# A change to a kernel

A Trainium2 kernel in raw Bass. Each change is traced through the code before it is run; then its result is given, and at the end why.

## The inputs

From the reference program:

~~~python
D_MODEL = 1024
BATCH = 1
SEQ = 256
DEPTH = 1
N_META = 16
CONV_DIM = 512
CONV_WIDTH = 31
N_HEADS = 8
QK_NOPE_DIM = 64
QK_ROPE_DIM = 32
QK_HEAD_DIM = QK_NOPE_DIM + QK_ROPE_DIM
V_HEAD_DIM = 64
Q_LORA_RANK = 256
KV_LORA_RANK = 128
ROPE_THETA = 10000.0
Q_BLOCK = 128
N_BRANCHES = 2
N_EXPERTS = 32
TOP_K = 4
D_FF = 1024
SWIGLU_LIMIT = 7.0
SWIGLU_ALPHA = 1.702
MOE_BLOCK = 256
NORM_EPS = 1e-6
NEG_INF = -1e30
COLS_CONV = 2 * CONV_DIM
COLS_Q = Q_LORA_RANK
COLS_KV = KV_LORA_RANK + QK_ROPE_DIM
COLS_GATE = N_BRANCHES * D_MODEL
IN_COLS = COLS_CONV + COLS_Q + COLS_KV + COLS_GATE
SPLITS = (COLS_CONV, COLS_CONV + COLS_Q, COLS_CONV + COLS_Q + COLS_KV)
kernel_name = 'hybrid_meta_conv_mla_moe_layer'
_drawn_inputs = setup_inputs
def setup_inputs(seed: int = 0) -> dict:
    key = jax.random.key(seed)
    ks = jax.random.split(key, 32)
    f32 = jnp.float32
    def w(k, shape, fan_in):
        return jax.random.normal(k, shape, f32) * (fan_in ** -0.5)
    def gain(k, shape):
        return 1.0 + 0.02 * jax.random.normal(k, shape, f32)
    def bias(k, shape, s=0.02):
        return s * jax.random.normal(k, shape, f32)
    Dp = DEPTH
    return {
        'x': jax.random.normal(ks[0], (BATCH, SEQ, D_MODEL), f32),
        'meta_tokens': jax.random.normal(ks[1], (N_META, D_MODEL), f32),
        'attn_norm_w': gain(ks[2], (Dp, D_MODEL)),
        'w_in': w(ks[3], (Dp, D_MODEL, IN_COLS), D_MODEL),
        'conv_dw_w': w(ks[4], (Dp, CONV_WIDTH, CONV_DIM), CONV_WIDTH),
        'conv_dw_b': bias(ks[5], (Dp, CONV_DIM)),
        'conv_ln_w': gain(ks[6], (Dp, CONV_DIM)),
        'conv_ln_b': bias(ks[7], (Dp, CONV_DIM)),
        'conv_pw2_w': w(ks[8], (Dp, CONV_DIM, D_MODEL), CONV_DIM),
        'q_a_norm_w': gain(ks[9], (Dp, Q_LORA_RANK)),
        'w_q_b': w(ks[10], (Dp, Q_LORA_RANK, N_HEADS * QK_HEAD_DIM), Q_LORA_RANK),
        'kv_a_norm_w': gain(ks[11], (Dp, KV_LORA_RANK)),
        'w_kv_b': w(ks[12], (Dp, KV_LORA_RANK, N_HEADS * (QK_NOPE_DIM + V_HEAD_DIM)), KV_LORA_RANK),
        'q_norm_w': gain(ks[13], (Dp, QK_HEAD_DIM)),
        'k_norm_w': gain(ks[14], (Dp, QK_HEAD_DIM)),
        'w_o_mla': w(ks[15], (Dp, N_HEADS * V_HEAD_DIM, D_MODEL), N_HEADS * V_HEAD_DIM),
        'gate_b': bias(ks[16], (Dp, COLS_GATE)),
        'w_out': w(ks[17], (Dp, D_MODEL, D_MODEL), D_MODEL),
        'ffn_norm_w': gain(ks[18], (Dp, D_MODEL)),
        'router_w': w(ks[19], (Dp, D_MODEL, N_EXPERTS), D_MODEL),
        'router_b': bias(ks[20], (Dp, N_EXPERTS), 0.01),
        'w_gate_up': w(ks[21], (Dp, N_EXPERTS, D_MODEL, 2 * D_FF), D_MODEL),
        'b_gate_up': bias(ks[22], (Dp, N_EXPERTS, 2 * D_FF)),
        'w_down': w(ks[23], (Dp, N_EXPERTS, D_FF, D_MODEL), D_FF),
        'b_down': bias(ks[24], (Dp, N_EXPERTS, D_MODEL)),
    }
def setup_inputs(seed=0):
    import zlib
    import numpy as np
    out = dict(_drawn_inputs(seed))
    spreads = {}
    factors = {'kv_a_norm_w': 3.008,
     'q_norm_w': 4.393,
     'k_norm_w': 3.296,
     'gate_b': 3.162,
     'b_gate_up': 5.309,
     'b_down': 6.093}
    for name, (base, spread) in spreads.items():
        noise = np.random.default_rng([zlib.crc32(name.encode()), seed]).standard_normal(out[name].shape)
        drawn = base * np.exp(spread * noise) if base else spread * noise
        out[name] = __import__('jax').numpy.asarray(drawn.astype(out[name].dtype))
    for name, factor in factors.items():
        out[name] = (out[name] * factor).astype(out[name].dtype)
    return out
~~~

## The kernel

This version passes the check below. Parts that the changes do not touch are left out, as marked.

~~~python
from contextlib import ExitStack
import numpy as np
import concourse.bass as bass
from concourse import mybir
F32 = mybir.dt.float32
BF16 = mybir.dt.bfloat16
I32 = mybir.dt.int32
U32 = mybir.dt.uint32
ALU = mybir.AluOpType
ACT = mybir.ActivationFunctionType
AX_X = mybir.AxisListType.X
P = 128
D = 1024
KD = D // P
SEQ = 256
META = 16
L = SEQ + META
# ... lines 18 to 20 left out
PAD = TAPS - 1 - META
H = 8
NOPE, ROPE, VD = 64, 32, 64
HD = NOPE + ROPE
# ... lines 25 to 28 left out
COL_G = COL_KV + KVL + ROPE
# ... lines 30 to 33 left out
EXTRA = SEQ * TOPK // SLOTS
GC, GR = 4, 2
DC, DR = 2, 4
PER, RING10 = GC + DC, 10
ROUND = 5
SIDE = [0, 1, 0, 1, 2]
LIMIT, ALPHA = 7.0, 1.702
EPS = 1e-6
NEG = -1e30
SCALE = float(HD) ** -0.5
C_ID, C_ONE, C_TRI, C_MASK, C_IOTA, C_RK, C_RQ, C_SEL, C_END = 0, 128, 256, 384, 656, 913, 1009, 1073, 1105
R_ATTN, R_DWB, R_LNW, R_LNB, R_QA, R_KVA, R_GB, R_FFN, R_END = 0, 8, 12, 16, 20, 22, 23, 39, 47
def constants():
    c = np.zeros((P, C_END), np.float32)
    c[:, C_ID:C_ID + P] = np.eye(P)
    c[:, C_ONE:C_ONE + P] = 1.0
    c[:, C_TRI:C_TRI + P] = np.triu(np.ones((P, P)), 1)
    c[:, C_MASK + 144:C_MASK + 272] = np.triu(np.full((P, P), NEG), 1)
    c[:, C_IOTA:C_IOTA + 257] = np.arange(257)
# ... lines 53 to 59 stand in the diff
    return c
HN = [("hn", 2, 0), ("hn", 0, 0), ("hn", 0, 1), ("hn", 1, 0), ("hn", 1, 1)]
HN_ACT = ("hn", 0, 1)
HN_DVE = [job for job in HN if job != HN_ACT]
OUT_PARTS = [(0, 0, 512), (0, 512, 512), (1, 0, 512), (1, 512, 256), (1, 768, 256)]
def bank_plan():
# ... lines 66 to 70 left out
    for i, job in enumerate(HN):
        add(job, 1 + i, "hn_act" if job == HN_ACT else "hn_ready", 1 if job == HN_ACT else HN_DVE.index(job) + 1)
    add("ckv", 6, "squares", 1)
    add("kpe", 7, "kpe_ready", 1)
    add("par", 5, "par_ready", 1)
# ... lines 76 to 78 left out
    order += [(("kvb", t, c), "v_ready", 2 * t + c + 1) for t in range(3) for c in range(2)]
# ... lines 80 to 83 left out
    for i, (job, release, value) in enumerate(order):
# ... lines 85 to 137 left out
def layer(nc, a, out):
    plan, turns = bank_plan()
    ctx = ExitStack()
    with ctx:
# ... lines 142 to 147 left out
        psum = ctx.enter_context(nc.psum_tensor("psum", [P, 8, 512], F32))
        def words(at, n):
            return arena[:, at:at + n]
        def grid(at, x, y):
            return words(at, x * y).rearrange("p (x y) -> p x y", x=x)
# ... lines 153 to 160 left out
        at = A0
        hnT = grid(at, KD, L); at += KD * L
        qnT = grid(at, 2, SEQ); at += 2 * SEQ
        ckvn = words(at, L); at += L
        sqq = grid(at, 2, SEQ); at += 2 * SEQ
        sqk = words(at, L); at += L
        kpeT = words(at, L); at += L
# ... lines 168 to 170 left out
        xpos = grid(B0, 3, D)
        junk = words(B0 + 3072, D)
        head_sq = [words(B0, 3 * H * HD), words(B0 + 3 * H * HD, 2 * H * HD)]
        gT = grid(B0, 16, SEQ)
        hc = grid(B0 + 4096, CT, PAD + L)
        sqc = grid(B0 + 4096, CT, SEQ)
        half_mix = grid(B0 + 5248, 2, SEQ)
        lnsum = grid(B0 + 5760, 2, SEQ)
        rsb = words(B0 + 6272, L)
        rsb2 = words(B0 + 6272 + L, SEQ)
        at = B0 + 8192
        q = grid(at, 2, H * HD); at += 2 * H * HD
        kk = grid(at, 3, H * HD); at += 3 * H * HD
        v = grid(at, 3, H * VD); at += 3 * H * VD
        wqb = grid(at, 2, H * HD); at += 2 * H * HD
        wkvb = words(at, H * 128)
        rows = grid(B0 + 8192, 2, P)
        wout = [grid(B0 + 8192 + CHUNK * c, KD, 512) for c in range(2)]
        const = words(W0, C_END)
        at = W0 + C_END
        par = words(at, R_END); at += R_END
        dw = words(at, TAPS * CT); at += TAPS * CT
        small = words(at, 384); at += 384
        WB = at
        acc = grid(at, CT, SEQ); at += CT * SEQ
        qT = grid(at, H, SEQ); at += H * SEQ
# ... lines 197 to 206 stand in the diff
        mixT = grid(WB + 1024, KD, SEQ)
        h1 = grid(WB + 3072, 2, D)
        at = WB + 5248
        at += D
        biasgu = words(at, FF); at += FF
        ov_s = words(at, 320)
        rwt = grid(at, KD, E); at += KD * E
        ph_first = grid(at, 2, SLOTS); at += 2 * SLOTS
        tk = words(at, 512); at += 512
        def half_words(at):
            return words(at, 64).bitcast(BF16).rearrange("p (t s) -> p t s", t=2)
        wp = [grid(at, 2, P), grid(WB + 5248, 2, P), grid(at + 256, 2, P)]; at += 512
        ph = [half_words(at), half_words(WB + 5120), half_words(at + 64)]; at += 128
        pick = [words(at, 64), words(WB + 5184, 64), rwt[:, 0:2, :].rearrange("p k e -> p (k e)"),
                rwt[:, 2:4, :].rearrange("p k e -> p (k e)"), words(at + 64, 64)]; at += 128
        xe = [grid(at, KD, SLOTS), grid(WB + 5504, KD, SLOTS), grid(at + 512, KD, SLOTS)]; at += 1024
        sT = [grid(at, 2, P), grid(WB + 6016, 2, P), grid(at + 256, 2, P)]; at += 512
        fnw = words(at, KD); at += KD
# ... lines 225 to 227 left out
        xn3 = words(WB, 3072).bitcast(BF16).rearrange("p (t s d) -> p t s d", t=2, s=3)
        remains = xe[0].rearrange("p k s -> p (k s)").rearrange("p (b n) -> p b n", b=2)
        at = WB + 3072
        g_s = words(at, 512); at += 512
        aT = grid(at, 4, P); at += 512
# ... lines 233 to 237 left out
        ident, ones = const[:, C_ID:C_ID + P], const[:, C_ONE:C_ONE + P]
        tri, iota = const[:, C_TRI:C_TRI + P], const[:, C_IOTA:C_IOTA + 257]
        sel = const[:, C_SEL:C_SEL + E]
        def cols(i, n):
            return small[:, i:i + n]
        ssx, rsx, knc, qnc, knr, qnr, hs = cols(0, 3), cols(3, 3), cols(6, 1), cols(7, 1), cols(8, 32), cols(40, 32), \
            cols(72, 24)
        mx, nmx, psm, prs = cols(96, 2), cols(98, 2), cols(100, 2), cols(102, 2)
# ... lines 246 to 257 left out
        in_x = [sem(f"in_x{t}") for t in range(3)]
# ... lines 259 to 264 left out
        for name in ("cols_clear pads_clear zero_clear pa_ready par_ready hn_act xss_ready xroot_ready xs_ready hn_ready "
                     "squares kpe_ready lvar_ready lroot_ready lat_ready csig_ready convin_ready v_ready "
                     "kraw_ready qraw_ready ksq_ready qsq_ready khvar_ready khroot_ready qhvar_ready qhroot_ready k_ready q_ready "
                     "kT_ready qT_ready max_ready exp_ready prob_ready probT_ready gT_ready gates_ready oT_ready conv_step "
# ... lines 269 to 271 left out
                     "hi_ready remains_ready mid_ready split_ready cnt_ready gate_ready overflow_ready used built gathered "
                     "xe_half xe_ready turned sT_ready g_ready a_step sg_ready act_ready aT_done aT_ready y_ready scattered0 scattered "
                     "fin_act fin_dve stored").split():
            sem(name)
# ... lines 276 to 281 stand in the diff
        win_parts.update({("g", j): [(0, COL_G + 256 * j, 256)] for j in range(8)})
        piece_at = {name: (i % RING, 16 * sum(len(win_parts[pieces[k]]) for k in range(i % RING, i + 1, RING)))
                    for i, name in enumerate(pieces)}
        piece_used = {"kv": (S.kpe_ready, 1), "q": (S.squares, 2)}
# ... lines 286 to 289 left out
        def span(t):
            return META + P * (t + 1)
        def h1_rows(t, c):
            y = h1[:, t, c // 2 * 512:(c // 2 + 1) * 512].rearrange("p (q j) -> p j q", j=4)
# ... lines 294 to 303 stand in the diff
                    sp.wait_ge(*piece_used[pieces[i - RING]])
                src = w_in.rearrange("(k p) c -> p k c", p=P)
                for to, frm, n in win_parts[name]:
                    sp.dma_start(win[slot][:, :, to:to + n], src[:, :, frm:frm + n]).then_inc(in_win[slot], 16)
            for i in range(2):
                load_win(i)
            sp.dma_start(const[:, P:C_END], a["const"][:, P:C_END]).then_inc(in_const, 16)
            for i in range(2, 4):
                load_win(i)
            sp.dma_start(wkvb, a["w_kv_b"][0]).then_inc(in_wkvb, 16)
            sp.dma_start(wqb, a["w_q_b"][0].rearrange("(k p) c -> p k c", p=P)).then_inc(in_wqb, 16)
            for i in range(4, 10):
                load_win(i)
            sp.dma_start(wo, a["w_o_mla"][0].rearrange("(k p) c -> p k c", p=P)).then_inc(in_wo, 16)
            sp.dma_start(pw2, a["conv_pw2_w"][0].rearrange("(k p) c -> p k c", p=P)).then_inc(in_pw2, 16)
            for i in range(10, len(pieces)):
                load_win(i)
            def load(e, piece, slot):
# ... lines 322 to 333 left out
                sp.dma_start(to, src).then_inc(in_slot[slot], 16)
            def load_pair(e, piece, slot):
                src = weights_gu[e:e + 1] if isinstance(e, int) else weights_gu[bass.ds(e, 1)]
                src = src[:, piece // 2 * 4 * P:(piece // 2 + 1) * 4 * P, :].rearrange("a (p j) f -> p (a j) f", j=4)
                sp.dma_start(pair_gu[slot // 2], src).then_inc(in_slot[slot], 16)
            def load_last():
                src = weights_dn[E - 1, DR * P:2 * DR * P, :].rearrange("(p j) f -> p j f", j=DR)
                slot = (E * PER - 1) % RING10
                for j in range(DR):
                    sp.dma_start(slot_dn[slot][:, j, :], src[:, j, :]).then_inc(in_last[j], 16)
            def load_piece(k):
                load(*piece_number(k), k % RING10)
            sp.wait_ge(*piece_used["g", 3])
            load_piece(0)
            sp.wait_ge(*piece_used["g", 5])
            load_piece(1)
            sp.wait_ge(S.oT_ready, 4)
# ... lines 351 to 353 left out
            for t in range(2):
                sp.dma_start(h1[:, t, :], x[t * P:(t + 1) * P, :]).then_inc(in_res, 16)
            sp.dma_start(rwt, a["router_w"][0].rearrange("(k p) e -> p k e", p=P)).then_inc(in_router, 16)
            sp.dma_start(router_bias, a["router_b"][0].partition_broadcast(P)).then_inc(in_router, 16)
            for k in (2, 3):
                load_piece(k)
            sp.wait_ge(S.ymix_ready, 4)
            load_piece(4)
            sp.wait_ge(S.mix_ready, 4)
            for k in (5, 6, 7):
                load_piece(k)
            for k in (8, 9):
                sp.wait_ge(S.h1_ready, 3 if k == 8 else 5)
                load_piece(k)
            def next_pieces(ks, used=0, expert=0):
                for k in ks:
# ... lines 370 to 373 left out
                    sp.wait_ge(S.used, used + (k + paired - RING10 + 1))
# ... lines 375 to 385 left out
            sp.wait_ge(S.used, piece_use(E - 3, DC - 1))
            sp.dma_start(x_end, x[0:P, :]).then_inc(in_end, 16)
            sp.wait_ge(S.overflow_ready, 1)
            count = sp.value_load(ovni[0:1, :], min_val=0, max_val=EXTRA)
            with sp.If(count > 0):
                with sp.Fori(0, count) as j:
                    e = sp.value_load(ove[0:1, bass.ds(j, 1)], min_val=0, max_val=E - 1)
                    sp.wait_ge(S.used, PER * j + PER * E)
                    for piece in range(PER):
                        load(e, piece, GC + piece)
            for i in range(4):
                sp.wait_ge(*((S.fin_act, 1) if i == 2 else (S.fin_dve, min(i + 1, 3))))
                sp.dma_start(out[0, (i // 2) * P:(i // 2 + 1) * P, (i % 2) * 512:(i % 2 + 1) * 512], ysb[:, i, :]
                             ).then_inc(S.stored, 16)
            sp.wait_ge(S.stored, 64)
        @block.gpsimd
        def _(pool):
# ... lines 403 to 406 left out
            with nc.allow_non_contiguous_dma(reason="one value a partition"):
                for to, src in [(knc, "k_norm_w"), (qnc, "q_norm_w")]:
                    pool.dma_start(to[0:NOPE, :], a[src][0, 0:NOPE].rearrange("(p a) -> p a", a=1)
                                   ).then_inc(in_cols, 16)
            for to, src in [(knr, "k_norm_w"), (qnr, "q_norm_w")]:
                pool.dma_start(to, a[src][0, NOPE:HD].partition_broadcast(P)
                               ).then_inc(in_cols, 16)
# ... lines 414 to 422 stand in the diff
                               ).then_inc(in_bias, 16)
                pool.dma_start(biasgu[E * (2 + o):E * (3 + o), 0:512], a["b_down"][0][:, 512 * o:512 * (o + 1)]
                               ).then_inc(in_bias, 16)
            with nc.allow_non_contiguous_dma(reason="the norm's weight in the order of the experts' rows"):
# ... lines 427 to 429 left out
        def _(pe):
            mm = nc.tensor.matmul
            def fill(job):
                bank, turn, _ = plan[job]
                if turn:
                    release, value = plan[turns[bank][turn - 1]][2]
                    pe.wait_ge(named[release], value)
                return psum[:, bank, :]
            def filled(job, ins):
                ins.then_inc(bank_full[plan[job][0]], 1)
            def busy(bank, times, n):
                for _ in range(times):
                    mm(psum[:, bank, 0:n], idle[:, 0:P], idle[:, 0:n], start=True, stop=True)
            pe.wait_ge(S.cols_clear, 3)
            busy(6, 3, SEQ)
            pe.wait_ge(in_ident, 16)
            pe.wait_ge(in_attn, 16)
            filled("pa", nc.tensor.transpose(fill("pa")[:, 0:KD], rows[R_ATTN:R_ATTN + KD, 0, :], ident[0:KD, 0:KD]))
            busy(6, 5, SEQ)
# ... lines 449 to 458 left out
            pe.wait_ge(S.hn_ready, 4)
# ... lines 460 to 469 left out
            for k in range(KD):
                g = k % 4
                last = mm(b[ROPE * g:ROPE * (g + 1), 0:L], win[piece_at["kv"][0]][:, k, P:P + ROPE], hnT[:, k, :],
                          start=(k < 4), stop=(k >= 4))
            filled("kpe", last)
            pe.wait_ge(in_rows, 16 * 8)
            b = fill("par")
            nc.tensor.transpose(b[:, 0:R_END], rows[0:R_END, 0, :], ident[0:R_END, 0:R_END])
            filled("par", nc.tensor.transpose(b[:, 128:128 + TAPS * CT], rows[0:TAPS * CT, 1, :],
                                              ident[0:TAPS * CT, 0:TAPS * CT]))
            b = fill("q")
            for j in range(2):
                last = project(b[:, j * SEQ:(j + 1) * SEQ], "q", P * j, P, META, SEQ)
            filled("q", last)
            def conv_tile(j):
                filled(("ca", j), project(fill(("ca", j))[:, 0:L], ("c", j), 0, P, 0, L))
                filled(("cg", j), project(fill(("cg", j))[:, 0:L], ("c", j), P, P, 0, L))
# ... lines 487 to 489 left out
            filled("ssk", mm(fill("ssk")[:, 0:L], ones, sqk, start=True, stop=True))
            pe.wait_ge(S.squares, 2)
            b = fill("ssq")[:, 0:SEQ]
            for j in range(2):
                last = mm(b, ones, sqq[:, j, :], start=(j == 0), stop=(j == 1))
            filled("ssq", last)
            conv_tile(1)
            pe.wait_ge(in_wkvb, 16)
# ... lines 498 to 509 stand in the diff
            pe.wait_ge(S.lat_ready, 2)
            for t in range(2):
                for c in range(2):
                    b = fill(("qb", t, c))[:, 0:384]
                    for k in range(2):
                        last = mm(b, qnT[:, k, t * P:(t + 1) * P], wqb[:, k, c * 384:(c + 1) * 384],
                                  start=(k == 0), stop=(k == 1))
                    filled(("qb", t, c), last)
            conv_tile(3)
            pe.wait_ge(S.k_ready, 1)
            for t in range(3):
                r = TR[t]
                for c in range(2 if t < 2 else 1):
                    b = fill(("kt", t, c))
                    for i in range(4 if t < 2 else 8):
                        h = 4 * c + i
                        last = nc.tensor.transpose(b[0:HD, r * i:r * (i + 1)], kk[0:r, t, h * HD:(h + 1) * HD],
                                                   ident[0:r, 0:r])
                    filled(("kt", t, c), last)
            pe.wait_ge(S.q_ready, 1)
            for t in range(2):
                for c in range(2):
                    b = fill(("qt", t, c))
                    for i in range(4):
                        h = 4 * c + i
                        last = nc.tensor.transpose(b[0:HD, P * i:P * (i + 1)], q[:, t, h * HD:(h + 1) * HD], ident)
                    filled(("qt", t, c), last)
            def scores(s):
                h, t = s // 2, s % 2
                filled(("s", s), mm(fill(("s", s))[:, 0:span(t)], qT[0:HD, h, t * P:(t + 1) * P],
                                    kT[0:HD, h, 0:span(t)], start=True, stop=True))
            def gate_tile(s, first, last):
                b = fill(("gate", s)) if first == 0 else psum[:, plan["gate", s][0], :]
                slot, value = piece_at["g", s // 2]
                pe.wait_ge(in_win[slot], value)
                for k in range(first, last):
                    ins = mm(b[:, 0:SEQ], win[slot][:, k, P * (s % 2):P * (s % 2) + P], hnT[:, k, META:META + SEQ],
                             start=(k == 0), stop=(k == KD - 1))
                if last == KD:
                    filled(("gate", s), ins)
            gate_tile(0, 0, 4)
            pe.wait_ge(S.kT_ready, 5)
            pe.wait_ge(S.qT_ready, 4)
            scores(0)
# ... lines 554 to 565 stand in the diff
                gate_tile(s, 4, KD)
                if s % 4 == 0 and s:
                    values(s // 4 - 1)
                if s + 1 < 2 * H:
# ... lines 570 to 578 stand in the diff
            pe.wait_ge(S.lnsum_ready, 1)
            filled("lnmu", mm(fill("lnmu")[:, 0:SEQ], ones, lnsum[:, 0, :], start=True, stop=True))
            values(H // 2 - 1)
            def mixer(job, w, act_t):
                b = fill(job)
                for i in range(2):
                    m = 2 * job[1] + i
                    for k in range(4):
                        last = mm(b[:, i * SEQ:(i + 1) * SEQ], w[:, k, m * P:(m + 1) * P], act_t[:, k, :],
                                  start=(k == 0), stop=(k == 3))
                filled(job, last)
            pe.wait_ge(in_wo, 16)
            pe.wait_ge(S.oT_ready, 4)
            for j in range(4):
                mixer(("ym", j), wo, oT)
                if j == 1:
                    pe.wait_ge(S.lnsum_ready, 2)
                    filled("lnvar", mm(fill("lnvar")[:, 0:SEQ], ones, lnsum[:, 0, :], start=True, stop=True))
# ... lines 597 to 603 left out
            def project_out(part, first, last):
# ... lines 605 to 631 left out
            def residual(t, c, first, last):
                mm(total(t, c)[:, first:last], ident, h1[:, t, c * 512 + first:c * 512 + last], start=(first == 0), stop=False,
                   skip_group_check=True)
# ... lines 635 to 650 left out
            filled(("rank", 0), mm(small_bank[:, RANK + E:RANK + 2 * E], ones, maskt[:, 0, :], start=False, stop=False,
                                   skip_group_check=True))
# ... lines 653 to 672 left out
            filled(("rank", 1), mm(small_bank[:, RANK + E:RANK + 2 * E], tri, maskt[:, 1, :], start=False, stop=True,
                                   skip_group_check=True))
# ... lines 675 to 694 left out
            def turn(n, i):
# ... lines 696 to 699 left out
                last.then_inc(S.turned, 1)
# ... lines 701 to 731 left out
            def down_bias(p, b=Y):
                for c in range(2):
                    rows_of = slice(E * (2 + c), E * (3 + c))
# ... lines 735 to 769 left out
            first = SIDE[-1]
# ... lines 771 to 820 left out
        def _(act):
            f = nc.scalar.activation
            def full(job):
                bank, turn, _ = plan[job]
                act.wait_ge(bank_full[bank], turn + 1)
                return psum[:, bank, :]
# ... lines 827 to 832 left out
            act.dma_start(ident, a["const"][:, C_ID:C_ID + P]).then_inc(in_ident, 16)
            act.wait_ge(S.cols_clear, 2)
            load_table(ACT.Sqrt)
            for src, row, n in [("conv_dw_b", R_DWB, 4), ("conv_ln_w", R_LNW, 4),
                                ("conv_ln_b", R_LNB, 4), ("q_a_norm_w", R_QA, 2), ("kv_a_norm_w", R_KVA, 1),
                                ("gate_b", R_GB, 16), ("ffn_norm_w", R_FFN, 8)]:
                act.dma_start(rows[row:row + n, 0, :], a[src][0].rearrange("(r c) -> r c", c=P)
                              ).then_inc(in_rows, 16)
# ... lines 841 to 847 stand in the diff
                f(rsx[:, t:t + 1], ssx[:, t:t + 1], ACT.Sqrt, scale=1.0 / D, bias=eps).then_inc(S.xroot_ready, 1)
            act.wait_ge(S.pa_ready, 1)
# ... lines 850 to 856 stand in the diff
            nc.scalar.copy(ckvn, b[:, 0:L])
            f(sqk, b[:, 0:L], ACT.Square).then_inc(S.squares, 1)
            nc.scalar.copy(kpeT, full("kpe")[:, 0:L]).then_inc(S.kpe_ready, 1)
            b = full("par")
            nc.scalar.copy(par[:, R_DWB:R_END], b[:, R_DWB:R_END])
            nc.scalar.copy(dw, b[:, 128:128 + TAPS * CT]).then_inc(S.par_ready, 1)
            b = full("q").rearrange("p (j n) -> p j n", j=2)
            nc.scalar.copy(qnT, b)
            f(sqq, b, ACT.Square).then_inc(S.squares, 1)
            def conv_gate(j):
                if j >= 2:
                    act.wait_ge(S.convin_ready, j - 1)
                f(sig[:, j % 2, :], full(("cg", j))[:, 0:L], ACT.Sigmoid).then_inc(S.csig_ready, 1)
            conv_gate(0)
            act.wait_ge(S.lvar_ready, 1)
            f(rsb, rsb, ACT.Sqrt).then_inc(S.lroot_ready, 1)
# ... lines 873 to 885 stand in the diff
                kv_heads = kk[0:TR[t], t, :].rearrange("p (h d) -> p h d", h=H)
                last = nc.scalar.copy(kv_heads[:, :, NOPE:HD], b[0:TR[t], t * ROPE:(t + 1) * ROPE].unsqueeze(1)
                                      .to_broadcast([TR[t], H, ROPE]))
            last.then_inc(S.kraw_ready, 1)
            act.wait_ge(S.kraw_ready, 1)
# ... lines 891 to 894 left out
            for t in range(2):
                for c in range(2):
                    nc.scalar.copy(q[:, t, c * 384:(c + 1) * 384], full(("qb", t, c))[:, 0:384]
# ... lines 898 to 900 left out
            conv_gate(3)
            act.wait_ge(in_cols, 64)
            for t in range(3):
                r = TR[t]
# ... lines 905 to 911 stand in the diff
            def heads_out(j):
                nc.scalar.copy(oT[:, j, :], full(("ot", j))[:, 0:SEQ]).then_inc(S.oT_ready, 1)
            def gate_out(s):
                f(gT[:, s, :], full(("gate", s))[:, 0:SEQ], ACT.Identity, bias=par[:, R_GB + s:R_GB + s + 1]
                  ).then_inc(S.gT_ready, 1)
            for s in range(2 * H):
                h, t = s // 2, s % 2
                act.wait_ge(S.max_ready, s + 1)
                f(prob[:, t, 0:span(t)], sm[:, t, 0:span(t)], ACT.Exp, bias=nmx[:, t:t + 1],
                  scale=qscale[:, t * H + h:t * H + h + 1], accum_out=psm[:, t:t + 1]).then_inc(S.exp_ready, 1)
                gate_out(s)
                if s % 4 == 1 and s > 4:
# ... lines 924 to 937 stand in the diff
            act.wait_ge(S.lncent_ready, 1)
            f(sqc, acc, ACT.Square).then_inc(S.lnsq_ready, 1)
            f(gT[:, 0:8, :], gT[:, 0:8, :], ACT.Sigmoid).then_inc(S.gates_ready, 1)
            act.wait_ge(S.lnvar_ready, 1)
            f(rsb2, rsb2, ACT.Sqrt).then_inc(S.lnroot_ready, 1)
            act.wait_ge(S.lny_ready, 1)
            for j in range(CT):
                last = f(acc[:, j, :], acc[:, j, :], ACT.Silu, bias=par[:, R_LNB + j:R_LNB + j + 1],
                         scale=par[:, R_LNW + j:R_LNW + j + 1])
# ... lines 947 to 951 left out
            def turned_in(part):
                t, c, n = OUT_PARTS[part]
                b = full(("ht",) + OUT_PARTS[part])[:, 0:n]
                nc.scalar.copy(hT[:, c // P:(c + n) // P, :], b.rearrange("p (k n) -> p k n", n=P)).then_inc(S.hT_ready, 1)
            def root(t, part):
                act.wait_ge(S.ssq_ready, part + 1)
                act.wait_ge(S.rest_ready, 2 * t + 1)
                f(rsh[:, t:t + 1], ssq[:, part:part + 1], ACT.Sqrt, scale=1.0 / D, bias=rest[:, 2 * t:2 * t + 1]
# ... lines 960 to 978 left out
            def high_part(m):
                t, c = m // GC, m % GC
                f(xn3[:, t, 0, 256 * c:256 * (c + 1)].rearrange("p (j q) -> p j q", j=GR), h1_rows(t, c), ACT.Copy,
                  scale=rsh[:, t:t + 1]
                  ).then_inc(S.hi_ready, 1)
            def middle_part(m):
                t, c = m // GC, m % GC
                act.wait_ge(S.remains_ready, m + 1)
                nc.scalar.copy(xn3[:, t, 1, 256 * c:256 * (c + 1)], remains[:, m % 2, :]).then_inc(S.mid_ready, 1)
# ... lines 988 to 995 left out
            def turned_out(n, i):
                act.wait_ge(S.turned, n + 1)
                nc.scalar.copy(sT[i], X[:, 0:2 * P].rearrange("p (t s) -> p t s", t=2)).then_inc(S.sT_ready, 1)
            def sigmoid(n):
                act.wait_ge(S.g_ready, n + 1)
                f(sg, g_s, ACT.Sigmoid, scale=ALPHA).then_inc(S.sg_ready, 1)
            def act_out(n, b=Y):
                act.wait_ge(S.aT_done, n + 1)
                nc.scalar.copy(aT, b.rearrange("p (c s) -> p c s", c=4)).then_inc(S.aT_ready, 1)
            def result_out(n, last_act=None, b=Y):
                if last_act is not None:
                    act.wait_ge(S.act_ready, last_act + 1)
                nc.scalar.copy(y_s, b).then_inc(S.y_ready, 1)
# ... lines 1009 to 1037 left out
            nc.scalar.copy(ysb[:, 2, :], psum[:, 2, :]).then_inc(S.fin_act, 1)
        @block.vector
        def _(dve):
            chain = [0]
            tt, ts, stt = nc.vector.tensor_tensor, nc.vector.tensor_scalar, nc.vector.scalar_tensor_tensor
            def link(ins):
                chain[0] += 1
                ins.then_inc(dve_step, 1)
                dve.wait_ge(dve_step, chain[0])
            def full(job):
                bank, turn, _ = plan[job]
                dve.wait_ge(bank_full[bank], turn + 1)
                return psum[:, bank, :]
            def scaled(i, t):
                dve.wait_ge(S.xroot_ready, i + 1)
                link(nc.vector.reciprocal(rsx[:, t:t + 1], rsx[:, t:t + 1]))
                r, parts = TR[t], 1 if t == 2 else 2
                for c in range(parts):
                    part = xpos[0:r, t, c * D // parts:(c + 1) * D // parts]
                    ts(part, part, rsx[0:r, t:t + 1], None, ALU.mult).then_inc(S.xs_ready, 1)
            def turned_in(job):
                _, t, c = job
# ... lines 1060 to 1066 stand in the diff
            dve.wait_ge(S.pa_ready, 1)
            turned_in(HN_DVE[0])
            scaled(2, 1)
            for job in HN_DVE[1:]:
                turned_in(job)
            dve.wait_ge(S.par_ready, 1)
            def conv_in(j):
                b = full(("ca", j))
                dve.wait_ge(S.csig_ready, j + 1)
                tt(hc[:, j, PAD:], b[:, 0:L], sig[:, j % 2, :], ALU.mult).then_inc(S.convin_ready, 1)
            taps = [(2 * pair + i, k) for pair in range(CT // 2) for k in range(TAPS) for i in range(2)]
            tap = iter(enumerate(taps))
            def conv_taps(n):
                for _ in range(n):
# ... lines 1081 to 1084 left out
                    if k == 0:
                        dve.wait_ge(S.convin_ready, j + 1)
                        ins = ts(acc[:, j, :], hc[:, j, 0:SEQ], w, par[:, R_DWB + j:R_DWB + j + 1], ALU.mult, ALU.add)
                    else:
                        dve.wait_ge(S.conv_step, at - 1)
                        ins = stt(acc[:, j, :], hc[:, j, k:k + SEQ], w, acc[:, j, :], ALU.mult, ALU.add)
                    ins.then_inc(S.conv_step, 1)
            dve.wait_ge(S.pads_clear, 1)
            conv_in(0)
            ts(rsb, full("ssk")[:, 0:L], 1.0 / KVL, EPS, ALU.mult, ALU.add).then_inc(S.lvar_ready, 1)
# ... lines 1095 to 1101 stand in the diff
                last = stt(qnT[:, j, :], qnT[:, j, :], par[:, R_QA + j:R_QA + j + 1], rsb2, ALU.mult, ALU.mult)
            last.then_inc(S.lat_ready, 1)
            conv_in(1)
            conv_taps(24)
# ... lines 1106 to 1108 left out
            def rotary(y, tiles, nr, rope, sq_ready):
                n, half = tiles * H, ROPE // 2
                heads = y.rearrange("p t (h d) -> p (t h) d", d=HD)
                weighted = tmp[:, 0:n * ROPE]
                link(tt(weighted.rearrange("p (g d) -> p g d", d=ROPE), heads[:, :, NOPE:HD],
                        nr.unsqueeze(1).to_broadcast([P, n, ROPE]), ALU.mult))
                w4 = weighted.rearrange("p (t h d) -> p t h d", t=tiles, h=H)
                y4 = y.rearrange("p t (h d) -> p t h d", d=HD)
                angles = const[:, rope:rope + ROPE * tiles].rearrange("p (t c) -> p t c", t=tiles)
                cos = angles[:, :, 0:half].unsqueeze(2).to_broadcast([P, tiles, H, half])
                sin = angles[:, :, half:ROPE].unsqueeze(2).to_broadcast([P, tiles, H, half])
                part = [tmp[:, (2 + i) * n * half:(3 + i) * n * half].rearrange("p (t h d) -> p t h d", t=tiles, h=H)
                        for i in range(4)]
                tt(part[0], w4[:, :, :, 0:half], cos, ALU.mult)
                tt(part[1], w4[:, :, :, half:ROPE], sin, ALU.mult)
                tt(part[2], w4[:, :, :, half:ROPE], cos, ALU.mult)
                link(tt(part[3], w4[:, :, :, 0:half], sin, ALU.mult))
                dve.wait_ge(sq_ready, 1)
                tt(y4[:, :, :, NOPE:NOPE + half], part[0], part[1], ALU.subtract)
                return tt(y4[:, :, :, NOPE + half:HD], part[2], part[3], ALU.add)
            def head_variance(ss, sq, ready):
                link(nc.vector.tensor_reduce(ss, sq.rearrange("p (g d) -> p g d", d=HD), AX_X, ALU.add))
                ts(ss, ss, 1.0 / HD, EPS, ALU.mult, ALU.add).then_inc(ready, 1)
# ... lines 1132 to 1136 left out
            link(nc.vector.reciprocal(hs, hs))
            k_heads = kk.rearrange("p t (h d) -> p (t h) d", d=HD)
            tt(k_heads, k_heads, hs.unsqueeze(2).to_broadcast([P, 3 * H, HD]), ALU.mult).then_inc(S.k_ready, 1)
            dve.wait_ge(S.qraw_ready, 4)
            rotary(q, 2, qnr, C_RQ, S.qsq_ready).then_inc(S.q_ready, 1)
            conv_in(3)
            head_variance(hsq, head_sq[1], S.qhvar_ready)
            for t in range(2):
                for c in range(2):
                    ts(qT[0:HD, 4 * c:4 * c + 4, t * P:(t + 1) * P],
                       full(("qt", t, c))[0:HD, :].rearrange("p (h j) -> p h j", h=4), qnc[0:HD, :], None,
                       ALU.mult).then_inc(S.qT_ready, 1)
            dve.wait_ge(S.qhroot_ready, 1)
            link(nc.vector.reciprocal(hsq, hsq))
            ts(qscale, hsq, SCALE, None, ALU.mult)
            link(ts(qnscale, hsq, -SCALE, None, ALU.mult))
            for s in range(2 * H):
                h, t = s // 2, s % 2
                b = full(("s", s))
                first = C_MASK + (P if t == 0 else 0)
                link(nc.vector.tensor_tensor_reduce(sm[:, t, 0:span(t)], b[:, 0:span(t)],
                                                    const[:, first:first + span(t)], 1.0, 4 * NEG, ALU.add, ALU.max,
                                                    mx[:, t:t + 1]))
                ts(nmx[:, t:t + 1], mx[:, t:t + 1], qnscale[:, t * H + h:t * H + h + 1], None, ALU.mult
                   ).then_inc(S.max_ready, 1)
# ... lines 1162 to 1168 stand in the diff
                link(tt(lnsum, y[:, 0:2, :], y[:, 2:4, :], ALU.add))
                tt(lnsum[:, 0, :], lnsum[:, 0, :], lnsum[:, 1, :], ALU.add).then_inc(S.lnsum_ready, 1)
            dve.wait_ge(S.conv_step, CT * TAPS)
            channel_sum(acc)
            mean_sum = full("lnmu")[:, 0:SEQ].unsqueeze(1).to_broadcast([P, CT, SEQ])
            stt(acc, mean_sum, -1.0 / CONV, acc, ALU.mult, ALU.add).then_inc(S.lncent_ready, 1)
            def attention_mix(j):
                b = full(("ym", j)).rearrange("p (i n) -> p i n", i=2)
                dve.wait_ge(S.gates_ready, 1)
                tt(mixT[:, 2 * j:2 * j + 2, :], b, gT[:, 8 + 2 * j:10 + 2 * j, :], ALU.mult
# ... lines 1179 to 1183 left out
            ts(rsb2, full("lnvar")[:, 0:SEQ], 1.0 / CONV, EPS, ALU.mult, ALU.add).then_inc(S.lnvar_ready, 1)
            dve.wait_ge(S.lnroot_ready, 1)
            link(nc.vector.reciprocal(rsb2, rsb2))
            tt(acc, acc, rsb2.unsqueeze(1).to_broadcast([P, CT, SEQ]), ALU.mult).then_inc(S.lny_ready, 1)
# ... lines 1188 to 1191 left out
            for j in range(4):
                b = full(("yc", j)).rearrange("p (i n) -> p i n", i=2)
# ... lines 1194 to 1207 left out
            def out_part(i):
                t, c, n = OUT_PARTS[i]
                y = h1[:, t, c:c + n]
                tt(y, full(("ho",) + OUT_PARTS[i])[:, 0:n], y, ALU.add).then_inc(S.h1_ready, 1)
# ... lines 1212 to 1232 left out
            def bounds(t):
                ts(bound[:, t:t + 1], v8[:, t, 0:1], -1.0, None, ALU.mult).then_inc(S.bound_ready, 1)
            def gates(t):
# ... lines 1236 to 1239 left out
                ts(gate[:, t, :], gate[:, t, :], inv4[:, t:t + 1], None, ALU.mult).then_inc(S.gate_ready, 1)
            def columns(base):
                return iota[:, 1:1 + SLOTS] if isinstance(base, int) else iota[:, bass.ds(base, SLOTS)]
            def build_rows(e, i, t, base):
                col = slice(e, e + 1) if isinstance(e, int) else bass.ds(e, 1)
# ... lines 1245 to 1248 left out
            def build_rest(e, i, p, base):
                col = slice(e, e + 1) if isinstance(e, int) else bass.ds(e, 1)
# ... lines 1251 to 1254 left out
                nc.vector.tensor_copy(pick[p], sel[:, col].to_broadcast([P, SLOTS])).then_inc(S.built, 1)
# ... lines 1256 to 1265 left out
            def rows_of(n, i):
                dve.wait_ge(S.gathered, n + 1)
                rows_out(i, 0, KD).then_inc(S.xe_ready, 1)
            def activations(n, used, after=None, first=False):
                dve.wait_ge(S.used, used)
                ts(g_s, G, LIMIT, None, ALU.min).then_inc(S.g_ready, 1)
                if not first:
                    dve.wait_ge(S.aT_done, n)
                ts(a_s, U, LIMIT, -LIMIT, ALU.min, ALU.max).then_inc(S.a_step, 1)
# ... lines 1275 to 1278 left out
                stt(a_s, a_s, 1.0, g_s, ALU.add, ALU.mult).then_inc(S.a_step, 1)
                dve.wait_ge(S.a_step, 2 * n + 2)
                dve.wait_ge(S.sg_ready, n + 1)
                tt(a_s, a_s, sg, ALU.mult).then_inc(S.act_ready, 1)
# ... lines 1283 to 1293 left out
            first = SIDE[-1]
# ... lines 1295 to 1308 left out
            rows_out(first, 0, GR, natural).then_inc(S.xe_half, 1)
            rows_out(first, GR, KD, natural).then_inc(S.xe_ready, 1)
# ... lines 1311 to 1314 left out
            nc.vector.tensor_copy(counts, full("cnt")[:, 0:E]).then_inc(S.cnt_ready, 1)
# ... lines 1316 to 1375 left out
            for i in range(2):
                tt(ysb[:, i, :], psum[:, i, :], x_end[:, 512 * i:512 * (i + 1)], ALU.add).then_inc(S.fin_dve, 1)
# ... lines 1378 to 1394 left out
~~~

## The check

Each version is built for the chip and then run in the instruction-level simulator with its race detector on. The run must end, and the outputs must be finite and agree with the reference within bounds. A version can fail by a data race, a semaphore race, a deadlock, NaN or inf, wrong values, a read of memory that it has not written, or a refusal by the build. The simulator fills memory that was never written with NaN and refuses most reads of bytes that still belong to an earlier tile.

## Change 1, to the kernel above

~~~diff
--- before.py
+++ after.py
@@ -53,7 +53,7 @@
     c[:, C_SEL:C_SEL + E] = np.tile(np.eye(E), (P // E, 1))
     half = ROPE // 2
     inv = np.float32(10000.0) ** (-np.arange(half, dtype=np.float32) / np.float32(half))
-    for col, first in [(C_RK, 0), (C_RK + 32, 128), (C_RK + 64, 256), (C_RQ, META), (C_RQ + 32, META + 128)]:
+    for col, first in [(C_RK, META), (C_RK + 32, META + 128), (C_RK + 64, 0), (C_RQ, META), (C_RQ + 32, META + 128)]:
         ang = (first + np.arange(P)).astype(np.float32)[:, None] * inv[None, :].astype(np.float32)
         c[:, col:col + half] = np.cos(ang)
         c[:, col + half:col + 2 * half] = np.sin(ang)
@@ -197,10 +197,13 @@
         kT = grid(at, H, L); at += H * L
         oT = grid(at, 4, SEQ); at += 4 * SEQ
         sig = grid(at, 2, L); at += 2 * L
+        ckvn4 = oT[:, 3, 0:P]
         tmp = words(at, 2304)
         prob = grid(at, 2, L); at += 2 * L
         sm = grid(at, 2, L); at += 2 * L
-        probT = words(at, 4 * 5 * P).rearrange("p (b h k) -> p b h k", b=2, h=2); at += 4 * 5 * P
+        probT = words(at, 4 * 3 * P).rearrange("p (b h k) -> p b h k", b=2, h=2); at += 4 * 3 * P
+        prob_meta = grid(at, 2, P); at += 2 * P
+        metaT = grid(at, 2, P); at += 2 * P
         assert at <= W0 + W
         idle = words(WB, SEQ)
         hT = grid(WB, KD, P)
@@ -276,6 +279,9 @@
         S = type("Semaphores", (), named)
         block = ctx.enter_context(nc.Block())
         TR = [P, P, META]
+        def places(t):
+            first = META + t * P if t < 2 else 0
+            return slice(first, first + TR[t])
         pieces = ["kv", "q"] + [("c", j) for j in range(CT)] + [("g", j) for j in range(8)]
         win_parts = {"kv": [(0, COL_KV, KVL + ROPE)], "q": [(0, COL_Q, QL)]}
         win_parts.update({("c", j): [(0, P * j, P), (P, CONV + P * j, P)] for j in range(CT)})
@@ -294,10 +300,9 @@
             return y[:, c % 2 * GR:(c % 2 + 1) * GR, :]
         @block.sync
         def _(sp):
-            sp.dma_start(xpos[0:META, 2, :], x[2 * P - META:SEQ, :]).then_inc(in_x[2], 16)
-            sp.dma_start(xpos[0:META, 0, :], a["meta_tokens"]).then_inc(in_x[0], 16)
-            sp.dma_start(xpos[META:P, 0, :], x[0:P - META, :]).then_inc(in_x[0], 16)
-            sp.dma_start(xpos[:, 1, :], x[P - META:2 * P - META, :]).then_inc(in_x[1], 16)
+            sp.dma_start(xpos[0:META, 2, :], a["meta_tokens"]).then_inc(in_x[2], 16)
+            for t in range(2):
+                sp.dma_start(xpos[:, t, :], x[t * P:(t + 1) * P, :]).then_inc(in_x[t], 16)
             def load_win(i):
                 slot, name = i % RING, pieces[i]
                 if i >= RING:
@@ -414,9 +419,8 @@
             nc.gpsimd.memset(hc[:, :, 0:PAD], 0.0).then_inc(S.pads_clear, 1)
             pool.wait_ge(S.par_ready, 1)
             nc.gpsimd.memset(kk[:, 2, :], 0.0).then_inc(S.pads_clear, 1)
-            nc.gpsimd.memset(v[:, 2, :], 0.0).then_inc(S.pads_clear, 1)
             pool.wait_ge(S.q_ready, 1)
-            nc.gpsimd.memset(probT[:, :, :, 0:2 * P], 0.0).then_inc(S.zero_clear, 1)
+            nc.gpsimd.memset(prob_meta, 0.0).then_inc(S.zero_clear, 1)
             pool.wait_ge(S.oT_ready, 4)
             for o in range(2):
                 pool.dma_start(biasgu[E * o:E * (o + 1), :], a["b_gate_up"][0][:, FF * o:FF * (o + 1)]
@@ -498,12 +502,13 @@
             pe.wait_ge(S.lat_ready, 1)
             for t in range(3):
                 for c in range(2):
-                    filled(("kvb", t, c), mm(fill(("kvb", t, c))[0:TR[t], :], ckvn[:, t * P:t * P + TR[t]],
-                                             wkvb[:, c * 512:(c + 1) * 512], start=True, stop=True))
+                    rows_of = ckvn[:, places(t)] if t < 2 else ckvn4
+                    filled(("kvb", t, c), mm(fill(("kvb", t, c)), rows_of, wkvb[:, c * 512:(c + 1) * 512], start=True,
+                                             stop=True))
             pe.wait_ge(S.kpe_ready, 1)
             b = fill("kpet")
             for t in range(3):
-                last = mm(b[0:TR[t], t * ROPE:(t + 1) * ROPE], kpeT[:, t * P:t * P + TR[t]], sel, start=True, stop=True)
+                last = mm(b[0:TR[t], t * ROPE:(t + 1) * ROPE], kpeT[:, places(t)], sel, start=True, stop=True)
             filled("kpet", last)
             conv_tile(2)
             pe.wait_ge(in_wqb, 16)
@@ -554,12 +559,16 @@
             def values(p):
                 b = fill(("ot", p))
                 pe.wait_ge(S.probT_ready, 4 * p + 4)
-                for tile, cols_from, first in ((0, 3 * P, 0), (1, P, 0), (2, 0, P)):
+                for i in range(2):
+                    h = 2 * p + i
+                    y, turned, vh = b[VD * i:VD * (i + 1), :], probT[:, p % 2, i, :], slice(h * VD, (h + 1) * VD)
+                    mm(y[:, 0:SEQ], v[:, 0, vh], turned[:, 0:2 * P], start=True, stop=False, skip_group_check=True)
+                    mm(y[:, P:SEQ], v[:, 1, vh], turned[:, 2 * P:3 * P], start=False, stop=False, skip_group_check=True)
+                for t in range(2):
                     for i in range(2):
-                        h = 2 * p + i
-                        last = mm(b[VD * i:VD * (i + 1), first:SEQ], v[:, tile, h * VD:(h + 1) * VD],
-                                  probT[:, p % 2, i, cols_from:cols_from + SEQ - first],
-                                  start=(tile == 0), stop=(tile == 2), skip_group_check=True)
+                        h, at = 2 * p + i, 32 * (2 * i + t)
+                        last = mm(b[VD * i:VD * (i + 1), t * P:(t + 1) * P], v[at:at + 32, 2, h * VD:(h + 1) * VD],
+                                  metaT[at:at + 32, p % 2, :], start=False, stop=True, skip_group_check=True)
                 filled(("ot", p), last)
             for s in range(2 * H):
                 h, t = s // 2, s % 2
@@ -570,9 +579,10 @@
                     gate_tile(s + 1, 0, 4)
                 pe.wait_ge(S.prob_ready, s + 1)
                 b = fill(("pt", s))
-                for i, tile in enumerate((0, 1) if t == 0 else (1, 0, 2)):
-                    n = min(P, span(t) - tile * P)
-                    last = nc.tensor.transpose(b[0:n, i * P:(i + 1) * P], prob[:, t, tile * P:tile * P + n], ident)
+                for tile in range(t + 1):
+                    last = nc.tensor.transpose(b[:, tile * P:(tile + 1) * P], prob[:, t, places(tile)], ident)
+                if s % 4 == 3:
+                    last = nc.tensor.transpose(b[:, 2 * P:3 * P], prob_meta[:, s // 4 % 2, :], ident)
                 filled(("pt", s), last)
                 if s + 1 < 2 * H:
                     scores(s + 1)
@@ -841,7 +851,7 @@
             act.dma_start(rows[0:TAPS * CT, 1, :], a["conv_dw_w"][0].rearrange("j (c p) -> (j c) p", p=P)
                           ).then_inc(in_rows, 16)
             for i, t in enumerate((2, 0, 1)):
-                act.wait_ge(in_x[t], 32 if t == 0 else 16)
+                act.wait_ge(in_x[t], 16)
                 r = TR[t]
                 f(junk[0:r, :], xpos[0:r, t, :], ACT.Square, accum_out=ssx[0:r, t:t + 1]).then_inc(S.xss_ready, 1)
                 act.wait_ge(S.xss_ready, i + 1)
@@ -850,7 +860,7 @@
             _, t, c = HN_ACT
             b = full(HN_ACT).rearrange("p (k j) -> p k j", k=4)
             for k in range(4):
-                last = f(hnT[:, 4 * c + k, t * P:(t + 1) * P], b[:, k, :], ACT.Copy,
+                last = f(hnT[:, 4 * c + k, places(t)], b[:, k, :], ACT.Copy,
                          scale=par[:, R_ATTN + 4 * c + k:R_ATTN + 4 * c + k + 1])
             last.then_inc(S.hn_act, 1)
             b = full("ckv")
@@ -873,13 +883,13 @@
             act.wait_ge(S.lvar_ready, 2)
             f(rsb2, rsb2, ACT.Sqrt).then_inc(S.lroot_ready, 1)
             conv_gate(1)
-            act.wait_ge(S.pads_clear, 3)
+            act.wait_ge(S.pads_clear, 2)
             for t in range(3):
                 for c in range(2):
-                    b = full(("kvb", t, c))[0:TR[t], :].rearrange("p (h d) -> p h d", h=4)
+                    b = full(("kvb", t, c)).rearrange("p (h d) -> p h d", h=4)
                     kv_heads = kk[0:TR[t], t, :].rearrange("p (h d) -> p h d", h=H)[:, 4 * c:4 * c + 4, :]
-                    v_heads = v[0:TR[t], t, :].rearrange("p (h d) -> p h d", h=H)[:, 4 * c:4 * c + 4, :]
-                    nc.scalar.copy(kv_heads[:, :, 0:NOPE], b[:, :, 0:NOPE])
+                    v_heads = v[:, t, :].rearrange("p (h d) -> p h d", h=H)[:, 4 * c:4 * c + 4, :]
+                    nc.scalar.copy(kv_heads[:, :, 0:NOPE], b[0:TR[t], :, 0:NOPE])
                     nc.scalar.copy(v_heads, b[:, :, NOPE:NOPE + VD]).then_inc(S.v_ready, 1)
             b = full("kpet")
             for t in range(3):
@@ -905,7 +915,7 @@
                 for c in range(2 if t < 2 else 1):
                     n = 4 if t < 2 else 8
                     b = full(("kt", t, c))[0:HD, 0:n * r].rearrange("p (h j) -> p h j", h=n)
-                    f(kT[0:HD, 4 * c:4 * c + n, t * P:t * P + r], b, ACT.Copy, scale=knc[0:HD, :]
+                    f(kT[0:HD, 4 * c:4 * c + n, places(t)], b, ACT.Copy, scale=knc[0:HD, :]
                       ).then_inc(S.kT_ready, 1)
             act.wait_ge(S.qhvar_ready, 1)
             f(hsq, hsq, ACT.Sqrt).then_inc(S.qhroot_ready, 1)
@@ -924,14 +934,13 @@
                     heads_out(s // 4 - 1)
                 b = full(("pt", s))
                 turned = probT[:, s // 4 % 2, h % 2, :]
-                act.wait_ge(S.zero_clear, 1)
                 if t == 0:
-                    nc.scalar.copy(turned[:, 3 * P:4 * P], b[:, 0:P])
-                    nc.scalar.copy(turned[0:META, P:2 * P], b[0:META, P:2 * P]).then_inc(S.probT_ready, 1)
+                    nc.scalar.copy(turned[:, 0:P], b[:, 0:P]).then_inc(S.probT_ready, 1)
                 else:
-                    nc.scalar.copy(turned[:, 2 * P:].rearrange("p (o q) -> p o q", q=P)[:, 0::2, :],
-                                   b[:, 0:2 * P].rearrange("p (o q) -> p o q", q=P))
-                    nc.scalar.copy(turned[0:META, 0:P], b[0:META, 2 * P:3 * P]).then_inc(S.probT_ready, 1)
+                    last = nc.scalar.copy(turned[:, P:3 * P], b[:, 0:2 * P])
+                    if s % 4 == 3:
+                        last = nc.scalar.copy(metaT[:, s // 4 % 2, :], b[:, 2 * P:3 * P])
+                    last.then_inc(S.probT_ready, 1)
             heads_out(3)
             act.wait_ge(S.gT_ready, 2 * H)
             f(gT[:, 8:16, :], gT[:, 8:16, :], ACT.Sigmoid).then_inc(S.gates_ready, 1)
@@ -1060,7 +1069,7 @@
                 n, r = 4 if t < 2 else 8, TR[t]
                 b = full(job)[:, 0:n * r].rearrange("p (k j) -> p k j", k=n)
                 w = par[:, R_ATTN + 4 * c:R_ATTN + 4 * c + n].unsqueeze(2).to_broadcast([P, n, r])
-                tt(hnT[:, 4 * c:4 * c + n, t * P:t * P + r], b, w, ALU.mult).then_inc(S.hn_ready, 1)
+                tt(hnT[:, 4 * c:4 * c + n, places(t)], b, w, ALU.mult).then_inc(S.hn_ready, 1)
             scaled(0, 2)
             nc.vector.tensor_copy(par[:, R_ATTN:R_ATTN + KD], full("pa")[:, 0:KD]).then_inc(S.pa_ready, 1)
             scaled(1, 0)
@@ -1095,7 +1104,9 @@
             ts(rsb2, full("ssq")[:, 0:SEQ], 1.0 / QL, EPS, ALU.mult, ALU.add).then_inc(S.lvar_ready, 1)
             dve.wait_ge(S.lroot_ready, 1)
             link(nc.vector.reciprocal(rsb, rsb))
-            stt(ckvn, ckvn, par[:, R_KVA:R_KVA + 1], rsb, ALU.mult, ALU.mult).then_inc(S.lat_ready, 1)
+            link(stt(ckvn, ckvn, par[:, R_KVA:R_KVA + 1], rsb, ALU.mult, ALU.mult))
+            nc.vector.tensor_copy(ckvn4.rearrange("p (g n) -> p g n", g=4),
+                                  ckvn[:, 0:32].unsqueeze(1).to_broadcast([P, 4, 32])).then_inc(S.lat_ready, 1)
             dve.wait_ge(S.lroot_ready, 2)
             link(nc.vector.reciprocal(rsb2, rsb2))
             for j in range(2):
@@ -1162,7 +1173,10 @@
                 conv_taps(2)
                 dve.wait_ge(S.exp_ready, s + 1)
                 link(nc.vector.reciprocal(prs[:, t:t + 1], psm[:, t:t + 1]))
-                ts(prob[:, t, 0:span(t)], prob[:, t, 0:span(t)], prs[:, t:t + 1], None, ALU.mult
+                dve.wait_ge(S.zero_clear, 1)
+                at = 32 * (s % 4)
+                ts(prob_meta[:, s // 4 % 2, at:at + META], prob[:, t, 0:META], prs[:, t:t + 1], None, ALU.mult)
+                ts(prob[:, t, META:span(t)], prob[:, t, META:span(t)], prs[:, t:t + 1], None, ALU.mult
                    ).then_inc(S.prob_ready, 1)
                 conv_taps(7 if s in (4, 8, 12) else 4)
             def channel_sum(y):
~~~

### Trace

1. The diff, hunk by hunk.
 - constants: the key rotary columns C_RK become first positions META, META+128, 0.
 - layout: new `ckvn4` in `oT[:, 3, 0:P]`; `probT` shrinks to 4·3·P; new `prob_meta` and `metaT`, 2·P each.
 - `places(t)`: 16:144, 144:272, 0:16.
 - sync: x tiles 0 and 1 are loaded whole, meta tokens go to tile 2, one DMA per `in_x`.
 - pool: the `v[:, 2, :]` memset is removed, and `prob_meta` is cleared instead of `probT`.
 - PE: kvb matmuls (all 128 rows for tile 2), kpet columns, `values`, the pt transposes.
 - ACT: `in_x` wait 16, hnT columns, `pads_clear` wait 2, v and kk copies, kT columns, probT and metaT copies.
 - DVE: hnT columns, linked `stt` plus the ckvn4 copy, and the `prob_meta` write with a `zero_clear` wait.

2. Token order. Tile 0 row r is x row r, position 16+r. `hnT[..., places(t)]` puts it there, in both the ACT and DVE writers; tile 2 goes to columns 0:16. The three slices cover 0:272 once. Convolution and projections read hnT by position, and q still starts at META. kpet takes `kpeT[:, places(t)]` into kk tile t, and the rotary angles start at 16, 144, 0, matching rows of tiles 0, 1, 2. kT returns by `places(t)`, so the scores and mask remain in position order: for t=0 the mask begins at C_MASK+128, giving 16 open columns and then the triangle at C_MASK+144. This closes.

3. Input semaphores. Each `in_x[t]` receives one DMA, 16, and ACT waits 16. The waits are met with full counts. DVE reads xpos after `xroot_ready`, which follows. Any other waiter on `in_x` is in left-out lines.

4. `pads_clear`. Pool now increments twice: hc, then kk. DVE waits 1, ACT waits 2. No printed wait for 3 remains. Who fills v tile 2 now? ACT copies `b[:, :, NOPE:NOPE+VD]` for all 128 partitions, and PE writes all of `fill(("kvb", t, c))` with M=128. Every row has a writer. kk tile 2 takes only `b[0:TR[t], ...]`, its other rows staying zero.

5. `ckvn4` bytes. oT starts at WB+1024+2048+2176 = WB+5248, so ckvn4 is WB+6016 to WB+6144. Is something live there when DVE writes it? idle ends at WB+256, and acc, qT and kT end at WB+5248. `sT[1]` at WB+6016 belongs to the expert phase. The only attention-phase writer of these bytes is `heads_out(3)`, which needs `ot` 3, behind all the kvb matmuls on PE. The Trainium skill's TensorE page states that MATMULs start and complete in program order, so those reads are finished. Closed.

6. ckvn to ckvn4 to PE. `link(stt(...))` makes DVE wait for `dve_step` before the copy, so the same-engine read sees finished bytes. The copy has shape [128,4,32] on both sides, with step 0 on the source. `lat_ready` is raised by the copy, hence after both writes, and PE waits 1 for kvb. The second `lat_ready` increment still belongs to qnT. Count unchanged.

7. Space. From WB+6272: sig 544 gives 6816, tmp 2304 gives 9120, prob 9664, sm 10208, probT 1536 gives 11744, prob_meta 12000, metaT 12256. Before, probT ended at 12768. It shrinks. tmp use peaks at 6·24·16 = 2304 and does not cross. The later tenants, such as fnw at 10496, are printed behind `oT_ready` 4, which comes after values(3) has read metaT. Lines 225 to 227 are left out.

8. prob_meta. s = 4p+2i+t, so `at = 32*(s%4)` = 32(2i+t): s=0 gives 0, s=6 gives 64 in buffer 1, s=15 gives 96 in buffer 1. Columns at+16 to at+31 stay zero from the memset. The memset waits `q_ready`, raised before the DVE loop; DVE then waits `zero_clear` 1, so there is no cycle. The ts carries no increment; is PE's read ordered? The next ts on DVE raises `prob_ready`, and VectorE is a strict FIFO queue; PE waits s+1 before transposing. The code's other unsignalled stores feed later increments as well: the three ops before `link(tt(part[3]...))` are of that kind. Reuse at s=8 comes after `full(("s", 8))`, which PE issues after the s=3 transpose. Closed.

9. In-place prob. The two ts ops read disjoint columns, 0:16 and 16:span. ACT overwrites `prob[:, t]` at s+2 after `max_ready` s+3, which DVE raises later. PE reads only `places(tile)`: 16:144 for t=0, also 144:272 for t=1.

10. pt and probT. For t=0, b[:,0:128] goes to turned 0:128. For t=1, b[:,0:256] goes to 128:384. For s=3, 7, 11, 15, b[:,256:384] is also written and copied to metaT. One `probT_ready` increment occurs per s, on the final copy, so releases and the wait 4p+4 keep their counts. For p=0: waits 4, met at s=3 with metaT[0] written. metaT[0] is rewritten at s=11, whose pt comes after values(0) at s=4 on PE. Closed.

11. Values arithmetic. The first mm: v tile 0 by turned 0:256, output columns 0:256, start. The second: v tile 1 by turned 256:384 into columns 128:256. Head i uses partitions 64i to 64i+63, so its start clears only its own two quadrants, and head 1's start leaves head 0's bits alone. The meta matmuls then have start False on set bits: they add. Tile 2's v rows at+0..15 are meta values, rows at+16..31 are tokens 0..15 (finite) times zero rows of metaT. lhsT and rhs both start at `at`, 0, 32, 64 or 96, legal row tiles; output starts at 0 or 64. Sum right: meta, tile 0, tile 1 once each.

12. Do the row tiles collide? The order is (row 0, partitions 0:64), (row 64, 64:128), (row 32, 0:64), (row 96, 64:128), one bank. Rows 0 and 32 both write quadrants 0 and 1, at columns 0:128 and 128:256. The Trainium skill's PSUM page says two TensorE writes from different row tiles into one bank × quadrant can raise the collision error when simultaneous. Nothing separates them but queue order. This is a real hazard on hardware. Whether the simulator's detector models overlap inside one engine is not shown: both are ordered PE instructions to disjoint bytes. It remains a possible B, not a certain one.

13. Names. `at` in the DVE loop becomes local there; `conv_taps` binds its own from the iterator in left-out lines. `rows_of` in the PE block is separately local in `down_bias`. No printed use breaks.

14. Weighing. Every count, layout and value traced closes. The only open place is step 12, the row tiles sharing bank and quadrants, which fails only if one engine's ordered matmuls are checked as concurrent. The riskiest new access otherwise is PE's read of `prob_meta`, closed by `pe.wait_ge(S.prob_ready, s + 1)` behind the in-order DVE write. The forecast is a pass, with a PSUM conflict as the main alternative.

Verdict before the run: it passes the check (chance of passing: 79 in 100).

### Result

The version failed with a data race.

~~~text
PsumBankConflict: PSUM bank conflict (core 0): PE WRITE(psum) and the earlier PE WRITE(psum) both use PSUM bank 0, partitions 0-31, and nothing orders them: the earlier instruction is PE instruction #248 and engine PE is only synchronized with PE instructions through #238. PSUM collision: two Tensor Engine matmuls from different row tiles (stationary operands at SBUF partitions 0 and 32, tiling mode 32x64) write the same PSUM bank quadrant (partitions 0-63 and 0-63) without ordering. The PE array runs different row tiles of one tiling mode concurrently; on trn2 this is NRT error 1004 (PSUM_COLLISION) at 4 or more fp32 columns per matmul and silently wrong sums at 1-2 columns.
Prior Instruction I-835 :  PE Matmult out=[dt.float32@psum_set:[[4096, 64], [1, 128]]] in=[dt.float32@arena_set+52316:[[53208, 32], [1, 128]], dt.float32@arena_set+29440:[[53208, 32], [1, 64]]] start_tensor_calc=False stop_tensor_calc=True tile_size=(32, 64) tile_position=(0, 0) 
Current Instruction I-837 :  PE Matmult out=[dt.float32@psum_set+128:[[4096, 64], [1, 128]]] in=[dt.float32@arena_set+1754972:[[53208, 32], [1, 128]], dt.float32@arena_set+1732096:[[53208, 32], [1, 64]]] start_tensor_calc=False stop_tensor_calc=True tile_size=(32, 64) tile_position=(32, 0) 
~~~

## Trying a fix

Step 12 found this: I-835 and I-837 are the `t` = 0 and `t` = 1 meta matmuls for `i` = 0, row tiles 0 and 32, both on partitions 0-63 of bank 0. The rows 64 and 96 pair repeats it; PE must wait for the first pair's completion.

~~~diff
--- before.py
+++ after.py
@@ -275,5 +275,5 @@
                      "hi_ready remains_ready mid_ready split_ready cnt_ready gate_ready overflow_ready used built gathered "
                      "xe_half xe_ready turned sT_ready g_ready a_step sg_ready act_ready aT_done aT_ready y_ready scattered0 scattered "
-                     "fin_act fin_dve stored").split():
+                     "fin_act fin_dve stored meta_half").split():
             sem(name)
         S = type("Semaphores", (), named)
@@ -566,8 +566,12 @@
                     mm(y[:, P:SEQ], v[:, 1, vh], turned[:, 2 * P:3 * P], start=False, stop=False, skip_group_check=True)
                 for t in range(2):
+                    if t == 1:
+                        pe.wait_ge(S.meta_half, 2 * p + 2)
                     for i in range(2):
                         h, at = 2 * p + i, 32 * (2 * i + t)
                         last = mm(b[VD * i:VD * (i + 1), t * P:(t + 1) * P], v[at:at + 32, 2, h * VD:(h + 1) * VD],
                                   metaT[at:at + 32, p % 2, :], start=False, stop=True, skip_group_check=True)
+                        if t == 0:
+                            last.then_inc(S.meta_half, 1)
                 filled(("ot", p), last)
             for s in range(2 * H):
~~~

Both `t` = 0 matmuls raise `meta_half`, so PE waits for 2p + 2 before either `t` = 1 matmul and both row-tile pairs become ordered. Later increments follow that wait in program order. No bytes are added and `bank_full` keeps one increment per job. One more semaphore is allocated. The remaining risk is a later conflict or wrong values that the early stop hid; the traced counts and sums leave that small. Chance of passing: 89 in 100.

The patched version passed the check.

The run confirms that ordering the `t` = 1 pair after the `t` = 0 pair passes; it was not run on a chip. The patch cures the fault and keeps the change, giving up overlap between the two pairs. The cause's "PE must wait for the first pair's completion" is too strong: each `t` = 1 matmul needs order only after the same head's `t` = 0 matmul. Whether either head's wait alone would pass was not tested.

## Why change 1 failed

The rule comes from the message and the Trainium skill's PSUM page: different row tiles of one tiling mode may run concurrently, and software must synchronise their writes to one bank and quadrant. Disjoint columns do not help. Before the change, every matmul in `values` contracted all 128 partitions, so no two row tiles met in the bank.

A chip would be harmed too: at 128 fp32 columns, above the 4 named, the skill page and the message both give error 1004.

The trace in hindsight. Step 12 found the exact pair of row tiles, then wrote: "both are ordered PE instructions to disjoint bytes. It remains a possible B, not a certain one." That left room for queue order and separate columns to satisfy the check. Its own citation of the PSUM page speaks of bank × quadrant, and the page says that software must synchronise different row tiles. Step 5's use of in-order matmuls, sound there, does not cover two row tiles. Step 14 then ranked this below a pass.

Step 9 closed the overwrite of `prob` with `max_ready`, a DVE signal, without saying why PE's transpose is finished. The reason is that `full(("s", s + 2))` waits for scores that PE issues after that transpose.

Step 7 miscounts the layout. The line `tmp = words(at, 2304)` does not advance `at`, so `prob` starts with `tmp` at WB+6816, `sm` is at WB+7360, `probT` at WB+7904, `prob_meta` at WB+9440 and `metaT` at WB+9696, ending at WB+9952; before the change `probT` ended at WB+10464. So "does not cross" is false: `tmp` lies over `prob`, `sm` and most of `probT`. Waits keep them apart: after its last use of `tmp`, which raises `q_ready`, DVE waits in later `link`s before it first writes `sm`, and ACT first writes `prob` after waiting for `max_ready` and `probT` after waiting for `bank_full`. The patch leaves this layout alone.

To carry over. When a change slices a matmul's contraction to 32 or 64 partitions, list each matmul's row tile with its output bank and quadrants. Two different row tiles of one tiling mode writing one bank and quadrant with no semaphore wait or explicit drain between them are a fault, whatever their columns or queue order.
